# A change to a kernel

A Trainium2 kernel in raw Bass. Each change is traced through the code before it is run; then its result is given, and at the end why.

## The inputs

From the reference program:

~~~python
D_MODEL = 1024
BATCH = 1
SEQ = 512
DEPTH = 2
CHUNK = 64
Q_BLOCK = 128
N_MIXERS = 2
SB_HEADS = 16
SB_HEAD_DIM = D_MODEL // SB_HEADS
DIFF_HEADS = 8
DIFF_HEAD_DIM = D_MODEL // (2 * DIFF_HEADS)
DIFF_V_DIM = 2 * DIFF_HEAD_DIM
ROPE_THETA = 500000.0
ROT_DIM = DIFF_HEAD_DIM // 4
D_FF = -(-8 * D_MODEL // (3 * 256)) * 256
EPS = 1e-6
NEG_INF = -1e30
N_SB = (DEPTH + 1) // 2
N_DIFF = DEPTH // 2
DEPTH_2 = 1
NORM_EPS = 1e-6
POOL_WINDOWS = (2, 4, 8, 16)
POOL_GROUPS = 4
POOL_WIDTH = D_MODEL // 2
POOL_GROUP_DIM = POOL_WIDTH // POOL_GROUPS
ATTN_HEADS = 8
ATTN_HEAD_DIM = 64
ATTN_WIDTH = ATTN_HEADS * ATTN_HEAD_DIM
SSD_HEAD_DIM = 64
SSD_WIDTH = D_MODEL
SSD_HEADS = SSD_WIDTH // SSD_HEAD_DIM
SSD_GROUPS = 2
SSD_STATE = 128
SSD_CONV = 4
SSD_CHUNK = 128
SSD_CONV_CH = SSD_WIDTH + 2 * SSD_GROUPS * SSD_STATE
N_BRANCH = 3
FFN_DIM = 2816
FFN_CONV = 3
IN_TOTAL = sum(IN_SPLITS)
_drawn_inputs = setup_inputs
def setup_inputs(seed=0):
    out = dict(first_inputs(seed))
    for name, value in second_inputs(seed + 1).items():
        if name != "x":
            out[name + "_2"] = value
    return out
def setup_inputs(seed=0):
    import zlib
    import numpy as np
    out = dict(_drawn_inputs(seed))
    spreads = {}
    factors = {'q_norm': 4.804,
     'k_norm': 4.826,
     'lambda_k1': 175.104,
     'lambda_q2': 6.997,
     'lambda_k2': 8.0,
     'sub_norm': 4.884,
     'norm_mix_2': 4.574,
     'ssd_conv_b_2': 6.147,
     'ssd_norm_2': 23.5,
     'norm_ffn_2': 6.045,
     'ffn_conv_b_2': 6.19,
     'norm_final_2': 25.535,
     'lambda_q1': 64.0,
     'ssd_d_2': 64.0,
     'pool_scale_2': 2.715}
    for name, (base, spread) in spreads.items():
        noise = np.random.default_rng([zlib.crc32(name.encode()), seed]).standard_normal(out[name].shape)
        drawn = base * np.exp(spread * noise) if base else spread * noise
        out[name] = jnp.asarray(drawn.astype(out[name].dtype))
    for name, factor in factors.items():
        out[name] = (out[name] * factor).astype(out[name].dtype)
    return out
~~~

## The kernel

This version passes the check below. Parts that the changes do not touch are left out, as marked.

~~~python
import numpy as np
import concourse.bass as bass
from concourse import mybir
from contextlib import ExitStack
P = 128
SEQ = 512
DM = 1024
KT = DM // P
DFF = 2816
FT = DFF // P
NB = SEQ // P
HIDE = -float(2 ** 100)
# ... lines 13 to 18 left out
TABLES = ["ident", "ones", "ones64"]
# ... lines 20 to 34 left out
def shape_tables():
    k, q = np.arange(P)[:, None], np.arange(P)[None, :]
    t = {
# ... lines 38 to 40 left out
        "ones": np.ones((P, P)),
# ... lines 42 to 49 left out
    for n, name in enumerate(TABLES):
        out[:, n * P:(n + 1) * P] = t[name]
    for n, name in enumerate(EXACT + MASKS):
        out[:, T_EXACT + n * P:T_EXACT + (n + 1) * P] = t[name]
    for g, w in enumerate(POOL_WINDOWS):
# ... lines 55 to 66 left out
class At:
    def __init__(self, first, reg=None, step=0):
        self.first, self.reg, self.step = first, reg, step
    def __add__(self, k):
        return At(self.first + k, self.reg, self.step)
    def of(self, times, plus=0):
        k = times * self.first + plus
        return k if self.reg is None else self.reg * (times * self.step) + k
    @property
    def slot(self):
        return self.first % 2
    def half(self):
        return At(self.first // 2, self.reg, self.step // 2)
    def ds(self, size=1):
        return bass.ds(self.of(size), size)
    def ds_from(self, first):
        return bass.ds(self.of(1, first), 1)
    def scale(self, m):
        return At(self.first * m, self.reg, self.step * m)
# ... lines 86 to 93 left out
def by_two(eng, pairs, fn, first=0):
    looped = pairs - first > 4
    if looped:
        with eng.Fori(0, (pairs - first) // 2 - 1) as i:
            fn(At(first, i, 2), False)
            fn(At(first + 1, i, 2), False)
    for n in range(pairs - 2 if looped else first, pairs):
# ... lines 101 to 103 left out
def three_blocks(nc, tables, x, positions, attn_norm, w_in, w_out, q_norm, k_norm, lambda_q1, lambda_k1,
# ... lines 105 to 111 left out
    U_POOL, U_FD, U_FOX, U_BC, U_SSD, U_MRG = 200, 204, 205, 217, 221, 237
    U_WO += [285]
    UNITS = 361 if until == 3 else 100 * until
    V_QKV, V_WO, V_FF, V_DN = [0, 84], [24, 108, 253], [32, 116, 261], [76, 160, 305]
    V_POOL, V_FD, V_FOX, V_BC, V_SSD, V_MRG = 168, 172, 173, 185, 189, 205
    R_INIT, R_WO, R_DN = 0, [8, 24, 40], [16, 32, 48]
    G_AFTER_WO, G_AFTER_DN = [R_FNORM, R_FNORM + 8, R_FNORM2], [R_ANORM + 8, R_MNORM, R_FINAL]
    ctx = ExitStack()
    with ctx:
        def sem(name):
            return ctx.enter_context(nc.semaphore(name))
# ... lines 123 to 139 left out
        sq = fixed("sq", [P, SEQ])
        sq_sum = fixed("sq_sum", [P, SEQ])
# ... lines 142 to 159 left out
        pos_i, turn, whole = new("pos_i", [P, SEQ], i32), new("turn", [P, SEQ]), new("whole", [P, SEQ])
# ... lines 161 to 179 left out
        q_sq, q_rs, q_n, q_c = (new(f"q_{k}", [P, SEQ]) for k in ("sq", "rs", "n", "c"))
# ... lines 181 to 186 left out
        o_sq, o_rs, o_n = (new(f"o_{k}", [P, SEQ]) for k in ("sq", "rs", "n"))
# ... lines 188 to 243 left out
        out_tok = new("out_tok", [P, NB, DM])
        new = place(105 * 1024)
        rs_tok = new("rs_tok", [P, NB])
# ... lines 247 to 256 left out
        lin = [ctx.enter_context(nc.psum_tensor(f"lin{s}", [P, SEQ], f32)) for s in range(2)]
        S2 = [ctx.enter_context(nc.psum_tensor(f"S{s}", [P, 2, SEQ], f32)) for s in range(2)]
        S = [S2[s // 2][:, s % 2, :] for s in range(4)]
        ob = ctx.enter_context(nc.psum_tensor("ob", [P, SEQ], f32))
        misc = ctx.enter_context(nc.psum_tensor("misc", [P, SEQ], f32))
        second_half = (ob, lin[(V_DN[2] + KT - 2) % 2], lin[(V_DN[2] + KT - 1) % 2], misc)
        def table(name):
            n = TABLES.index(name)
            return tab[:, n * P:(n + 1) * P]
# ... lines 266 to 282 left out
        sq_ready, sq_sums = sem("sq_ready"), sem("sq_sums")
        x_sq = sem("x_sq")
        ss_done = sem("ss_done")
        rs_ready = sem("rs_ready")
        resid = sem("resid")
        stored = sem("stored")
# ... lines 289 to 306 left out
        mg_sig, mg_step, fin_step, fin_tr = sem("mg_sig"), sem("mg_step"), sem("fin_step"), sem("fin_tr")
        fin_first, fin_second = sem("fin_first"), sem("fin_second")
# ... lines 309 to 312 left out
        def out_bank(l, f):
            return {2: (misc, S[0])[l], 3: (S[0], S[1])[l]}.get(f, lin[(V_WO[l] + f) % 2])
# ... lines 315 to 318 left out
        def _(sp):
            N_SETUP = [0]
            def setup(dst, src, to=setup_in):
                sp.dma_start(dst, src).then_inc(to, 16)
                N_SETUP[0] += 1
            def load(u, w, col, kt0=0, kts=KT):
                sp.wait_ge(lo_ready, u.of(1, 1))
                if kts == 4:
                    sp.sem_inc(sp_turn, 1)
                sp.dma_start(raw[u.slot][:, 0:kts, :], kview(w)[:, kt0:kt0 + kts, bass.ds(col, P)])\
                  .then_inc(raw_in[u.slot], 16)
            sp.dma_start(tab[:, :], tables[:, 0:T_EXACT]).then_inc(tab_in, 16)
            sp.dma_start(rows[0][R_ANORM:R_ANORM + 16, :], attn_norm.rearrange("l (k p) -> (l k) p", p=P)).then_inc(tab_in, 16)
            for c, x_c in enumerate(x_in):
                k = slice(2 * P * c, 2 * P * c + 2 * P)
                sp.dma_start(x_tok[:, :, k], x[0].rearrange("(b p) d -> p b d", p=P)[:, :, k]).then_inc(x_c, 16)
# ... lines 335 to 355 left out
            for n, v in enumerate((lambda_q1, lambda_k1, lambda_q2, lambda_k2)):
# ... lines 357 to 363 left out
            def qkv(layer, pairs, w, u0, cols):
                def one(n, last=None, loaded=0):
                    for j, c in enumerate(cols[loaded:], loaded):
# ... lines 367 to 370 left out
                by_two(sp, pairs, one, 0 if u0 else 2)
            def tiles(n, w, u0):
                def one(f, last=None):
                    load(f + u0, w, f.of(P))
                by_two(sp, n, one)
            def gate_up(wg, cg, wu, cu, u0):
# ... lines 377 to 379 left out
                by_two(sp, FT, one)
            def down(w, u0):
# ... lines 382 to 385 left out
                by_two(sp, KT, one)
# ... lines 387 to 391 left out
            if until == 3:
                w2 = w_in_2[0]
                for g in range(4):
                    load(At(U_POOL + g), w2, P * g)
                u = At(U_FD)
                sp.wait_ge(lo_ready, u.of(1, 1))
                for c, x0, n, s_in in ((0, X_F, 8, fd_in), (32, X_DT, 16, raw_in[u.slot])):
                    sp.dma_start(raw[u.slot][:, :, c:c + n], kview(w2)[:, :, x0:x0 + n]).then_inc(s_in, 16)
                qkv(2, 4, w2, U_FOX, (X_Q, X_Q + 512, X_Q + 1024))
                for t in range(4):
                    load(At(U_BC + t), w2, X_BC + P * BC_TILES[t])
                for n in range(KT):
                    load(At(U_SSD + 2 * n), w2, X_XS + P * n)
                    load(At(U_SSD + 2 * n + 1), w2, X_Z + P * n)
                def merge_tile(f, last=None):
                    for b, (w, kts) in enumerate(((p_pool_2, 4), (p_attn_2, 4), (p_ssd_2, KT))):
                        load(f.scale(6) + (U_MRG + 2 * b), w2, f.of(P, X_GATE + DM * b))
                        load(f.scale(6) + (U_MRG + 2 * b + 1), w[0], f.of(P), 0, kts)
                by_two(sp, KT, merge_tile)
                tiles(KT, w_out_2[0], U_WO[2])
                gate_up(ffn_up_2[0], 0, ffn_up_2[0], DFF, U_FF[2])
                down(ffn_down_2[0], U_DN[2])
                for b in range(NB):
                    sp.wait_ge(fin_first, b + 1)
                    sp.wait_ge(fin_second, b + 1)
                    sp.dma_start(out[0, P * b:P * b + P, :], out_tok[:, b, :]).then_inc(stored, 16)
                sp.wait_ge(stored, 64)
                return
            sp.wait_ge(resid, 3 * (R_DN[until - 1] + 8))
            sp.dma_start(out.rearrange("o (k p) t -> p (o k) t", p=P), xT[:, :, :]).then_inc(stored, 16)
            sp.wait_ge(stored, 16)
        @block.scalar
        def _(act):
            act.sem_inc(sq_ready, CREDIT)
            act.sem_inc(sb_w, CREDIT)
            act.sem_inc(df_ors, CREDIT)
            def hi(u):
                act.wait_ge(raw_in[u.slot], u.half().of(16, 16))
                act.wait_ge(lin_done, u.of(1, 1))
                act.activation(w_hi[u.slot][:, :, :], raw[u.slot][:, :, :], ACT.Copy).then_inc(hi_ready, 1)
            def squares(v, r):
                act.wait_ge(evac, v.of(1, 1 + CREDIT))
                act.wait_ge(sq_sums, r.of(1, 2))
                act.activation(sq[:, :], xt[r.slot][:, :], ACT.Square).then_inc(sq_ready, 1)
            def token_scale(n, u=None):
                if u is not None:
                    hi(At(u + 1))
                if n:
                    act.wait_ge(ss_done, n)
                act.activation(rsB[:, :], misc[:, :], ACT.Ln, scale=1.0 / DM, bias=eps_col).then_inc(rs_ready, 1)
                act.wait_ge(rs_ready, 2 * n + 1)
                act.activation(rsB[:, :], rsB[:, :], ACT.Exp, scale=-0.5).then_inc(rs_ready, 1)
            def rotary_and_exps():
                act.wait_ge(prep, PREP_TURN)
                act.activation(sinT[:, :], turn[:, :], ACT.Sin).then_inc(prep_act, 1)
                act.activation(whole[:, :], turn[:, :], ACT.Abs).then_inc(prep_act, 1)
# ... lines 448 to 450 left out
                act.preload_act_table_set("natural_log_exp_and_others")
# ... lines 452 to 493 left out
            def differential(u0, v0):
                def exps(n, i):
                    N = P * (i + 1)
                    act.wait_ge(df_max, n.of(12, 3 * i + 3))
                    for m in range(2):
                        act.activation(prob[i % 2][m][:, 0:N], S[2 * (i % 2) + m][:, 0:N], ACT.Exp,
# ... lines 500 to 503 left out
                def qk_scale(n, j):
                    rs = q_inv[n.slot][:, :, :] if j else q_rs[:, :]
                    sums = S[0][:, 0:2 * NB].rearrange("p (b m) -> p b m", m=2) if j else ob[:, :]
# ... lines 507 to 510 left out
                def keep_turned(n, i):
# ... lines 512 to 514 left out
                    act.activation(diffT[:, 0:i + 1, P * i:P * i + P],
                                   misc[:, 0:P * (i + 1)].rearrange("p (j c) -> p j c", c=P), ACT.Copy).then_inc(df_copied, 1)
                def values(n):
                    act.wait_ge(df_vtr, n.of(1, 1))
                    act.activation(vt[n.slot][:, :, :], misc[:, :].rearrange("p (b c) -> p b c", b=NB), ACT.Copy)\
                       .then_inc(df_vt, 1)
                def out_norm(n):
# ... lines 522 to 524 left out
                    act.activation(o_rs[:, :], S[2][:, :], ACT.Ln, scale=1.0 / P, bias=eps_col).then_inc(df_ors, 1)
# ... lines 526 to 566 left out
            def residual_begun(u0, v0, r0):
                def squares_of(f):
                    act.wait_ge(evac, v0 + f + 1 + CREDIT)
                    act.wait_ge(sq_sums, r0 + f + 2)
                    act.activation(sq[:, :], xT[:, f, :], ACT.Square).then_inc(sq_ready, 1)
# ... lines 572 to 588 left out
            def swiglu(u0, v0):
                def one(f, last, first=False):
                    if not first:
# ... lines 592 to 613 left out
            def forgetting():
# ... lines 615 to 620 left out
                def keep(n, i):
# ... lines 622 to 625 left out
                    act.activation(fprobT[:, :, 0:i + 1, P * i:P * i + P],
                                   S2[i % 2][:, :, 0:P * (i + 1)].rearrange("p a (j c) -> p a j c", c=P),
                                   ACT.Copy).then_inc(fx_copied, 1)
                def values(n):
                    act.wait_ge(fx_vtr, n + 1)
                    act.activation(fvt[n % 2][:, :, :], misc[:, :].rearrange("p (b c) -> p b c", b=NB), ACT.Copy)\
# ... lines 632 to 649 left out
            def bc_tiles():
                for t in range(4):
                    if t == 2:
                        hi(At(U_SSD))
                    act.wait_ge(cv_step, 4 * t + 4)
                    if t == 2:
                        act.wait_ge(bc_tr, 2)
                    act.activation((Bf, CT[0], Bf, CT[1])[t][:, :], conv[:, :], ACT.Silu).then_inc(cv_silu, 1)
            def ssd():
                def silu_x(n):
                    act.wait_ge(cv_step, 16 + 4 * n + 4)
                    act.activation(xs[n % 2][:, :], conv[:, :], ACT.Silu).then_inc(cv_silu, 1)
                def silu_z(n):
                    act.wait_ge(evac, V_SSD + 2 * n + 2 + CREDIT)
                    act.activation(zs[n % 2][:, :], z_raw[:, :], ACT.Silu).then_inc(sd_z, 1)
                def group_log(g):
                    act.wait_ge(sd_gs, 4 * g + 4)
                    act.activation(grs[g][:, :], S[3][:, :], ACT.Ln, scale=1.0 / 512, bias=eps_col).then_inc(sd_grs, 1)
                def group_root(g):
                    act.wait_ge(sd_grs, 2 * g + 1)
                    act.activation(grs[g][:, :], grs[g][:, :], ACT.Exp, scale=-0.5).then_inc(sd_grs, 1)
                hi(At(U_SSD + 1))
                silu_x(0)
                hi(At(U_SSD + 2))
                silu_z(0)
                for n in range(KT):
                    hi(At(U_SSD + 2 * n + 3))
                    for a in range(2):
                        act.wait_ge(sd_dec, 2 * n + a + 1)
                        act.activation(E[a][:, :], S[a][:, :], ACT.Exp).then_inc(sd_E, 1)
                    for a in range(2):
                        for c in range(NB):
                            k = slice(P * c, P * c + P)
                            act.activation(L[a][:, k], S[a][:, k], ACT.Relu, scale=-1.0,
                                           bias=cT[:, c, 2 * n + a:2 * n + a + 1]).then_inc(sd_gap, 1)
                        act.wait_ge(sd_gap, NB * (2 * n + a + 1))
                        act.activation(L[a][:, :], L[a][:, :], ACT.Exp, scale=-1.0).then_inc(sd_L, 1)
                    if n == 5:
                        group_root(0)
                    if n < KT - 1:
                        silu_x(n + 1)
                    hi(At(U_SSD + 2 * n + 4))
                    if n < KT - 1:
                        silu_z(n + 1)
                    else:
                        act.wait_ge(evac, V_MRG + 1 + CREDIT)
                        act.activation(g_sig[1][:, :], m_sum[:, :], ACT.Sigmoid).then_inc(mg_sig, 1)
                        hi(At(U_MRG + 3))
                    act.wait_ge(sd_out, 2 * n + 2)
                    act.wait_ge(sd_gs, n)
                    act.activation(y_sq[:, :], y_raw[:, n, :], ACT.Square).then_inc(sd_sq, 1)
                    if n == 4:
                        group_log(0)
                group_log(1)
                group_root(1)
            def merge():
                def one(f, last, first=False):
                    for b in range(3):
                        if first and b == 0:
                            continue
                        if not (first and b == 1):
                            hi(f.scale(6) + (U_MRG + 2 * b + 1))
                        hi(f.scale(6) + (U_MRG + 2 * b + 2))
                        act.wait_ge(evac, f.of(6, V_MRG + 2 * b + 1 + CREDIT))
                        act.activation(g_sig[b % 2][:, :], g_raw[b % 2][:, :], ACT.Sigmoid).then_inc(mg_sig, 1)
                        if first and b == 1:
                            for n in range(4, KT):
                                act.wait_ge(sd_post, POST_SCALED[n])
                                act.activation(ys_hi[:, n, :], y_raw[:, n, :], ACT.Copy).then_inc(sd_hi, 1)
# ... lines 719 to 721 left out
            def conv_swiglu(u0):
                def one(f, last, first=False):
                    if not first:
# ... lines 725 to 731 left out
            act.preload_act_table_set("natural_log_exp_and_others")
            act.wait_ge(tab_in, 32)
            eps_col = tab[:, T_EPS:T_EPS + 1]
            for f in range(KT):
# ... lines 736 to 738 left out
                act.activation((sq, sq_sum)[f % 2][:, :], xT[:, f, :], ACT.Square).then_inc(sq_ready, 1)
                if f == 0:
                    act.wait_ge(vec_ready, 1)
                act.activation(h_hi[:, f, :], xT[:, f, :], ACT.Copy, scale=vec[:, R_ANORM + f:R_ANORM + f + 1]).then_inc(x_hi, 1)
# ... lines 743 to 747 left out
            for l in range(min(until, 2)):
# ... lines 749 to 756 left out
                residual(U_DN[l], 3, V_DN[l], R_DN[l], end)
                act.preload_act_table_set("natural_log_exp_and_others")
                token_scale(2 * l + 2, None if end else (U_QKV[1], U_POOL)[l])
            if until == 3:
                for k in range(1, 4):
                    if k == 3:
                        act.wait_ge(fd_in, 16)
                    hi(At(U_POOL + 1 + k))
                forget_and_dt()
                forgetting()
                bc_tiles()
                ssd()
                merge()
                residual(U_WO[2], 1, V_WO[2], R_WO[2])
                token_scale(5, U_FF[2])
                conv_swiglu(U_FF[2])
                act.preload_act_table_set("natural_log_exp_and_others")
                residual(U_DN[2], 3, V_DN[2], R_DN[2], True)
                act.wait_ge(ss_done, 6)
                act.activation(rs_tok[:, :], misc[:, 0:16 * NB:16], ACT.Ln, scale=1.0 / DM, bias=eps_col).then_inc(rs_ready, 1)
                act.wait_ge(rs_ready, 13)
                act.activation(rs_tok[:, :], rs_tok[:, :], ACT.Exp, scale=-0.5).then_inc(rs_ready, 1)
                act.wait_ge(rs_ready, 14)
                for b in range(NB):
                    act.wait_ge(fin_tr, b + 1)
                    act.activation(out_tok[:, b, 0:SEQ], S[b][:, :], ACT.Copy, scale=rs_tok[:, b:b + 1]).then_inc(fin_first, 1)
        @block.vector
        def _(dve):
            dve.sem_inc(evac, CREDIT)
            dve.sem_inc(lo_ready, CREDIT)
            dve.sem_inc(sq_sums, 1 + KT)
            for one_ahead in (sb_o, mg_step):
                dve.sem_inc(one_ahead, 1)
            dve.sem_inc(df_o, 3)
            LIN0 = 1 + CREDIT
            def leave(v, u):
                dve.wait_ge(lin_done, u.of(1, LIN0))
            def split(u):
                dve.wait_ge(hi_ready, u.of(1, 1))
                dve.tensor_tensor(w_lo[u.slot][:, :, :], raw[u.slot][:, :, :], w_hi[u.slot][:, :, :].bitcast(f32),
                                  ALU.subtract).then_inc(lo_ready, 1)
            def keep_row(l, f):
                w = (U_WO[l] + f) % 2
                dve.tensor_copy(w7_hi[f][:, :], w_hi[w][:, KT - 1, :].bitcast(f32)).then_inc(wo_row, 1)
                dve.tensor_copy(w7_lo[f][:, :], w_lo[w][:, KT - 1, :].bitcast(f32)).then_inc(wo_row, 1)
# ... lines 802 to 808 left out
            def residual_rest(v, f, r, gain, last):
# ... lines 810 to 818 left out
                if not last:
                    dve.wait_ge(sq_ready, r.of(1, 1 + CREDIT))
                    dve.wait_ge(sq_sums, r.of(1, 2))
                    dve.tensor_tensor(sq_sum[:, :], sq_sum[:, :], sq[:, :], ALU.add).then_inc(sq_sums, 1)
            def residual(v0, u0, r0, gain, per=1):
                if r0 > KT:
                    dve.wait_ge(ss_done, r0 // KT - 1)
                dve.memset(sq_sum[:, :], 0.0).then_inc(sq_sums, 1)
# ... lines 827 to 837 left out
            def residual_begun(l, gain):
                v0, u0, r0 = At(V_WO[l]), At(U_WO[l]), At(R_WO[l])
                if l:
                    dve.wait_ge(ss_done, R_WO[l] // KT - 1)
                dve.memset(sq_sum[:, :], 0.0).then_inc(sq_sums, 1)
# ... lines 843 to 848 left out
                def rest(f):
                    g = vec[:, gain + f:gain + f + 1]
                    r = (r0 + f).first
# ... lines 852 to 856 left out
                    if f < KT - 1:
                        dve.wait_ge(sq_ready, r + 1 + CREDIT)
                        dve.wait_ge(sq_sums, r + 2)
                        dve.tensor_tensor(sq_sum[:, :], sq_sum[:, :], sq[:, :], ALU.add).then_inc(sq_sums, 1)
# ... lines 861 to 877 left out
            def stick_breaking(u0, v0):
# ... lines 879 to 884 left out
                def values(n):
                    dve.wait_ge(sb_vtr, n.of(1, 1))
                    dve.tensor_copy(vt[n.slot][:, :, :], misc[:, :].rearrange("p (b c) -> p b c", b=NB))\
# ... lines 888 to 934 left out
                dve.wait_ge(rs_ready, 2)
# ... lines 936 to 946 left out
            def differential(u0, v0):
                def maxima(n, i):
                    s = Steps(dve, df_max, n.scale(12) + 3 * i)
                    dve.wait_ge(df_z, n.of(4, i + 1))
                    for m in range(2):
                        s.did(dve.tensor_reduce(dmax[:, i % 2, m:m + 1], S[2 * (i % 2) + m][:, 0:P * (i + 1)], AX.X, ALU.max))
# ... lines 953 to 1066 left out
            def pooling():
# ... lines 1068 to 1079 left out
                for g, w in enumerate(POOL_WINDOWS):
# ... lines 1081 to 1153 left out
            def dt_tokens():
                dve.wait_ge(fd_tr, 1)
                dve.tensor_copy(dtT[:, :, :, :], misc[:, 0:P].rearrange("p (k c h) -> p k c h", k=2, c=NB)).then_inc(fd_kept, 1)
                dve.tensor_copy(cT[:, :, :], misc[:, P:P + 64].rearrange("p (c h) -> p c h", c=NB)).then_inc(fd_kept, 1)
# ... lines 1158 to 1218 left out
            def bc_tiles():
# ... lines 1220 to 1227 left out
                for g in range(2):
                    if g:
                        causal_conv(8 + BC_TILES[3], At(V_BC + 3), At(U_BC + 3), 3)
                        causal_conv(0, At(V_SSD), At(U_SSD), 4)
                        split(At(U_SSD + 1))
                    dve.wait_ge(bc_tr, 2 * g + 1)
                    dve.tensor_copy(Bt[g][:, :, :], misc[:, :].rearrange("p (b c) -> p b c", b=NB)).then_inc(bc_kept, 1)
                    dve.wait_ge(bc_tr, 2 * g + 2)
                    dve.tensor_tensor(CB[g][:, :].rearrange("p (c l) -> p c l", c=NB),
                                      S[0][:, :].rearrange("p (c l) -> p c l", c=NB),
                                      table_r("keep_ssd").bitcast(f32).unsqueeze(1).to_broadcast([P, NB, P]),
                                      ALU.mult).then_inc(bc_kept, 1)
                    if g == 0:
                        split(At(U_SSD))
            def ssd():
                def x_tile(n):
                    causal_conv(n, At(V_SSD + 2 * n), At(U_SSD + 2 * n), 4 + n)
                def z_tile(n):
                    v = At(V_SSD + 2 * n + 1)
                    leave(v, At(U_SSD + 2 * n + 1))
                    dve.wait_ge(sd_z, n)
                    dve.tensor_tensor(z_raw[:, :], lin[v.slot][:, :], rsB[:, :], ALU.mult).then_inc(evac, 1)
                def x_tokens(n):
                    dve.wait_ge(sd_tr, n + 1)
                    x4 = misc[:, :].rearrange("p (c a d) -> p c a d", c=NB, a=2)
                    for k, dst in enumerate((xd, xdd)):
# ... lines 1254 to 1256 left out
                def states(n):
                    s = Steps(dve, sd_h, At(5 * n))
                    dve.wait_ge(sd_st, n + 1)
                    s.did(dve.tensor_copy(state[:, 0, :], S[2][:, 0:P]))
                    for c in (1, 2):
                        s.settle()
                        for a in range(2):
                            k = slice(64 * a, 64 * a + 64)
                            s.did(dve.scalar_tensor_tensor(state[:, c, k], state[:, c - 1, k], E[a][:, P * c + P - 1:P * c + P],
                                                           S[2][:, P * c + 64 * a:P * c + 64 * a + 64], ALU.mult, ALU.add))
                split(At(U_SSD + 2))
                x_tokens(0)
                z_tile(0)
                for n in range(KT):
                    g = n // 4
                    split(At(U_SSD + 2 * n + 3))
# ... lines 1273 to 1284 left out
                    split(At(U_SSD + 2 * n + 4))
# ... lines 1286 to 1414 left out
            def last_residual():
                dve.wait_ge(ss_done, R_DN[2] // KT - 1)
                dve.memset(sq_sum[:, :], 0.0).then_inc(sq_sums, 1)
                for f in range(KT):
                    v, r, u = At(V_DN[2] + f), At(R_DN[2] + f), At(U_DN[2] + 3 * f + 2)
                    split(u)
                    if f < KT - 1:
                        split(u + 1)
                    dve.wait_ge(sq_ready, r.of(1, 1))
                    leave(v, u)
                    dve.tensor_tensor(xt[r.slot][:, :], lin[v.slot][:, :], xT[:, f, :], ALU.add).then_inc(evac, 1)
                    dve.wait_ge(evac, v.of(1, LIN0))
                    dve.tensor_scalar(xT[:, f, :], xt[r.slot][:, :], vec[:, R_FINAL + f:R_FINAL + f + 1], None, ALU.mult)\
                       .then_inc(fin_step, 1)
                    if f < KT - 1:
                        dve.wait_ge(sq_ready, r.of(1, 1 + CREDIT))
                        dve.wait_ge(sq_sums, r.of(1, 2))
                        dve.tensor_tensor(sq_sum[:, :], sq_sum[:, :], sq[:, :], ALU.add).then_inc(sq_sums, 1)
                        split(u + 2)
            def final():
                dve.wait_ge(rs_ready, 14)
                for b in range(NB):
                    dve.wait_ge(fin_tr, NB + b + 1)
                    dve.tensor_scalar(out_tok[:, b, SEQ:DM], second_half[b][:, :], rs_tok[:, b:b + 1], None, ALU.mult)\
                       .then_inc(fin_second, 1)
            prep_steps = Steps(dve, prep, At(0))
            def prepare():
                s = prep_steps
                dve.wait_ge(setup_in, 16 * SETUPS)
                dve.tensor_copy(masks[:, :], exact_in[:, len(EXACT) * P:]).then_inc(exact_done, 1)
                dve.tensor_copy(exact[:, :], exact_in[:, 0:len(EXACT) * P]).then_inc(exact_done, 1)
                s.did(dve.tensor_copy(turn[:, :], pos_i[:, :]))
                s.settle()
                s.did(dve.tensor_scalar(turn[:, :], turn[:, :], tab[:, T_FREQ:T_FREQ + 1], None, ALU.mult))
                s.settle()
                s.did(dve.tensor_scalar(whole[:, :], turn[:, :], float(1 / (2 * np.pi)), ROUND, ALU.mult, ALU.add))
                s.settle()
                s.did(dve.tensor_scalar(whole[:, :], whole[:, :], ROUND, None, ALU.subtract))
                for part in TWO_PI:
                    s.settle()
                    s.did(dve.scalar_tensor_tensor(turn[:, :], whole[:, :], -part, turn[:, :], ALU.mult, ALU.add))
                s.settle()
                s.did(dve.tensor_scalar(turn[:, :], turn[:, :], PI, -PI, ALU.min, ALU.max))
# ... lines 1458 to 1489 left out
            for f in range(KT):
                dve.wait_ge(x_tr, f + 1)
                dve.tensor_copy(xT[:, f, :], S[f % 4][:, :]).then_inc(x_kept, 1)
# ... lines 1493 to 1498 left out
            for l in range(min(until, 2)):
                if l:
                    dve.wait_ge(rs_ready, 4 * l + 2)
                (stick_breaking, differential)[l](U_QKV[l], V_QKV[l])
                residual_begun(l, G_AFTER_WO[l])
                dve.wait_ge(rs_ready, 4 * l + 4)
                swiglu(l, U_FF[l], V_FF[l])
                residual(V_DN[l], U_DN[l] + 2, R_DN[l], G_AFTER_DN[l], 3)
            if until == 3:
                dve.wait_ge(rs_ready, 10)
# ... lines 1509 to 1515 left out
                dve.wait_ge(rs_ready, 12)
# ... lines 1517 to 1520 left out
        def _(pe):
            pe.sem_inc(lin_done, CREDIT)
            pe.sem_inc(df_pv, 1)
            def product(u, v, hi, lo, k0=0, kts=KT, first=True, last=True, parts=(0, 1, 2), ks=None, late=None, free=None):
                acc, wh, wl = lin[v.slot][:, :], w_hi[u.slot], w_lo[u.slot]
                ks = range(kts) if ks is None else ks
                for part in parts:
                    if part == 0:
                        pe.wait_ge(hi_ready, u.of(1, 1))
                        if first:
                            pe.wait_ge(evac, v.of(1, 1) if free is None else free)
                    if part == 2:
                        pe.wait_ge(lo_ready, u.of(1, 1 + CREDIT))
                    for k in ks:
                        if late and part < 2 and k == kts - 1:
                            pe.wait_ge(late[0], late[1 + part])
                        ins = pe.matmul(acc, (wh, wh, wl)[part][:, k, :], (hi, lo, hi)[part][:, k0 + k, :],
                                        start=first and part == 0 and k == 0, stop=last and part == 2 and k == kts - 1)
                if 2 in parts and ks[-1] == kts - 1:
                    ins.then_inc(lin_done, 1)
            def sum_squares(r0):
                pe.wait_ge(sq_sums, r0 + KT + 1)
                pe.matmul(misc[:, :], table("ones"), sq_sum[:, :], start=True, stop=False)
                pe.wait_ge(sq_ready, r0 + KT + CREDIT)
                pe.matmul(misc[:, :], table("ones"), sq[:, :], start=False, stop=True).then_inc(ss_done, 1)
            def begin_out(l, f, parts, rows=range(KT - 1)):
                u, acc = At(U_WO[l] + f), out_bank(l, f)
                wh, wl = w_hi[u.slot], w_lo[u.slot]
                for part in parts:
                    if part == 0:
# ... lines 1551 to 1553 left out
                    if part == 2:
                        pe.wait_ge(lo_ready, u.of(1, 1 + CREDIT))
                    for k in rows:
                        ins = pe.matmul(acc[:, :], (wh, wh, wl)[part][:, k, :], (o_hi, o_lo, o_hi)[part][:, k, :],
                                        start=part == 0 and k == 0, stop=False, skip_group_check=True)
                if f < 2 and 2 in parts and KT - 2 in rows:
                    ins.then_inc(lin_done, 1)
            def end_out(l, late):
                k = KT - 1
                sem_o, o_hi_there, o_lo_there = late
                def row(f, part):
                    w = (U_WO[l] + f) % 2
                    if f < 2:
                        w_row = (w7_lo if part == 2 else w7_hi)[f][:, :]
                    else:
                        w_row = (w_lo if part == 2 else w_hi)[w][:, k, :]
                    return pe.matmul(out_bank(l, f)[:, :], w_row, (o_hi, o_lo, o_hi)[part][:, k, :], start=False, stop=part == 1,
                                     skip_group_check=True)
                pe.wait_ge(wo_row, 4 * l + 4)
                pe.wait_ge(sem_o, o_hi_there)
                for f in range(3):
                    for part in (0, 2):
                        row(f, part)
# ... lines 1577 to 1580 left out
                for part in (0, 2):
                    row(3, part)
                row(3, 1).then_inc(lin_done, 1)
            def stick_breaking(u0, v0, late):
                def scores(n, g):
# ... lines 1586 to 1592 left out
                    for a in range(2):
                        ins = pe.matmul(S2[g % 2][:, a, 0:P], mask("ident"), mask("hide_sb"), start=False, stop=True,
                                        skip_group_check=True)
                    ins.then_inc(sb_z, 1)
                def exponents(n, g):
                    j = NB - 1 - g
                    pe.wait_ge(sb_soft, n.of(SB_SOFT[NB], SB_SOFT[g + 1]))
                    for a in range(2):
                        for part in (soft_hi, soft_lo):
                            ins = pe.matmul(S2[g % 2][:, a, 0:SPAN[j]], table_r("neg_from"), part[:, a, OFF[j]:OFF[j] + SPAN[j]],
                                            start=False, stop=True, skip_group_check=True)
                    if g:
                        for a in range(2):
                            for part in (soft_hi, soft_lo):
                                ins = pe.matmul(S2[g % 2][:, a, P:SPAN[j]], table_r("neg_before"),
                                                part[:, a, OFF[j + 1]:OFF[j + 1] + SPAN[j + 1]],
                                                start=False, stop=True, skip_group_check=True)
                    ins.then_inc(sb_exp_in, 1)
                def weigh(n, g):
# ... lines 1612 to 1616 left out
                    for a in range(2):
                        cols = slice(64 * a, 64 * a + 64)
                        ins = pe.matmul(ob[cols, P * j:SEQ], vt[n.slot][:, j, cols], wgt[:, a, OFF[j]:OFF[j] + SPAN[j]],
                                        start=g == 0, stop=g == NB - 1, skip_group_check=True)
                    if g == NB - 1:
                        ins.then_inc(sb_pv, 1)
                def turn_values(n):
                    pe.wait_ge(evac, n.of(3, v0 + 3 + CREDIT))
                    pe.wait_ge(sb_vt, n.of(1))
                    for b in range(NB):
                        ins = pe.transpose(misc[:, b * P:(b + 1) * P], vf[:, b * P:(b + 1) * P], table("ident"))
# ... lines 1628 to 1686 left out
            def differential(u0, v0, late):
                def scores(n, i):
# ... lines 1689 to 1691 left out
                    for m in range(2):
                        rows_, dst = slice(64 * m, 64 * m + 64), S[2 * (i % 2) + m]
                        pe.matmul(dst[:, 0:N], qb[n.slot][rows_, P * i:P * i + P], kb[n.slot][rows_, 0:N], start=True, stop=True)
                    for m in range(2):
                        rows_ = slice(64 * m, 64 * m + 64)
                        ins = pe.matmul(S[2 * (i % 2) + m][:, N - 64:N], mask("hide_diff")[rows_, :],
                                        mask("ident")[rows_, 64 * m:64 * m + 1].to_broadcast([64, 64]), start=False, stop=True,
                                        skip_group_check=True)
                    ins.then_inc(df_z, 1)
                def turn_diff(n, i):
# ... lines 1702 to 1704 left out
                    for j in range(i + 1):
                        ins = pe.transpose(misc[:, P * j:P * j + P], diff[i % 2][:, P * j:P * j + P], table("ident"))
                    ins.then_inc(df_tr, 1)
                def qk_sum(n, j, ahead=True):
# ... lines 1709 to 1711 left out
                    if j == 0:
                        pe.matmul(ob[:, :], table("ones64"), q_sq[:, :], start=True, stop=True).then_inc(df_sum, 1)
                        return
                    for b in range(NB):
                        ins = pe.matmul(S[0][:, 2 * b:2 * b + 2], q_sq[:, P * b:P * b + P], table("ones64")[:, 0:P:64], start=True,
# ... lines 1717 to 1726 left out
                def turn_values(n, v_at):
                    pe.wait_ge(evac, v_at)
                    for b in range(NB):
                        ins = pe.transpose(misc[:, b * P:(b + 1) * P], vf[:, b * P:(b + 1) * P], table("ident"))
                    ins.then_inc(df_vtr, 1)
                def out_sum(n):
                    pe.wait_ge(df_osq, n.of(1, 1))
                    pe.wait_ge(df_p, n.of(8, 8))
                    pe.matmul(S[2][:, :], table("ones"), o_sq[:, :], start=True, stop=True).then_inc(df_osum, 1)
# ... lines 1736 to 1785 left out
                sum_squares(R_DN[0])
# ... lines 1787 to 1793 left out
            def residual(u0, v0, hi, lo, parts, late, begun=None):
                def one(f, last=None, late=None, ks=None):
                    for n, (k0, kts) in enumerate(parts):
# ... lines 1797 to 1815 left out
            def pooling(late):
# ... lines 1817 to 1819 left out
                for g in range(4):
                    product(At(U_POOL + g), At(V_POOL + g), h_hi, h_lo, late=None if g else late)
                    if g == 0:
                        sum_squares(R_DN[1])
# ... lines 1824 to 1827 left out
            def forgetting(last_mix):
                def linear(n, j, parts=(0, 1, 2)):
                    product(At(U_FOX + 3 * n + j), At(V_FOX + 3 * n + j), h_hi, h_lo, parts=parts)
                def turn_values(n):
# ... lines 1832 to 1834 left out
                    for b in range(NB):
                        ins = pe.transpose(misc[:, b * P:(b + 1) * P], fv[:, b * P:(b + 1) * P], table("ident"))
                    ins.then_inc(fx_vtr, 1)
                def scores(n, i):
# ... lines 1839 to 1845 left out
                    for a, (r, e) in enumerate(half):
                        pe.matmul(S2[i % 2][:, a, 0:N], table_r("pick")[r, 64 + e:65 + e].to_broadcast([64, P]), c_fox[r, 0:N],
                                  start=False, stop=True, skip_group_check=True)
                    for a in range(2):
                        ins = pe.matmul(S2[i % 2][:, a, P * i:N], mask("ident"), mask("hide_causal"), start=False,
                                        stop=True, skip_group_check=True)
                    ins.then_inc(fx_z, 1)
                def turn(n, i):
                    pe.wait_ge(fx_n, 3 * (4 * n + i) + 3)
                    for a in range(2):
                        for j in range(i + 1):
                            ins = pe.transpose(S2[i % 2][:, a, P * j:P * j + P], fprob[i % 2][:, a, P * j:P * j + P], table("ident"))
                    ins.then_inc(fx_tr, 1)
# ... lines 1859 to 1873 left out
                def turn_decays():
                    pe.wait_ge(fd_step, FD_ALL)
                    for k, src in enumerate((fd_z, fd_l, fd_c)):
                        for c in range(NB):
                            ins = pe.transpose(misc[:, 64 * k + 16 * c:64 * k + 16 * c + 16], src[32:48, P * c:P * c + P],
                                               table("ident")[32:48, 32:48])
                    ins.then_inc(fd_tr, 1)
                pe.wait_ge(fd_step, FD_FOX)
                for n in range(4):
# ... lines 1883 to 1892 left out
                    turn(n, 0)
                    turn(n, 1)
# ... lines 1895 to 1900 left out
                    turn(n, 2)
                    turn(n, 3)
# ... lines 1903 to 1906 left out
            def bc_tiles():
                def group(g):
                    pe.wait_ge(cv_silu, 2 * g + 2)
                    pe.wait_ge(bc_kept, 2 * g)
                    for b in range(NB):
                        ins = pe.transpose(misc[:, b * P:(b + 1) * P], Bf[:, b * P:(b + 1) * P], table("ident"))
                    ins.then_inc(bc_tr, 1)
                    for c in range(NB):
                        k = slice(P * c, P * c + P)
                        ins = pe.matmul(S[0][:, k], Bf[:, k], CT[g][:, k], start=True, stop=True)
# ... lines 1917 to 1919 left out
                product(At(U_SSD), At(V_SSD), h_hi, h_lo)
                group(1)
                product(At(U_SSD + 1), At(V_SSD + 1), h_hi, h_lo)
            def group_sum(n):
# ... lines 1924 to 1926 left out
                pe.matmul(S[3][:, :], table("ones"), y_sq[:, :], start=n % 4 == 0, stop=n % 4 == 3).then_inc(sd_gs, 1)
            def ssd():
                def turn_x(n):
                    pe.wait_ge(cv_silu, 4 + n + 1)
                    for b in range(NB):
                        ins = pe.transpose(misc[:, b * P:(b + 1) * P], xs[n % 2][:, b * P:(b + 1) * P], table("ident"))
# ... lines 1933 to 1935 left out
                for n in range(KT):
                    g = n // 4
                    for a in range(2):
                        r, e = slice(64 * a, 64 * a + 64), 2 * n + a
                        pick = table_r("pick")[r, e:e + 1]
                        pe.matmul(S[a][:, :], pick.to_broadcast([64, P]), c_ssd[r, :], start=True, stop=True).then_inc(sd_dec, 1)
                    product(At(U_SSD + 2 * n + 2), At(V_SSD + 2 * n + 2), h_hi, h_lo, parts=(0,))
                    pe.wait_ge(sd_xd, 2 * n + 2)
                    for c in range(3):
                        ins = pe.matmul(S[2][:, P * c:P * c + P], Bt[g][:, c, :], xdd[n % 2][:, c, :], start=True, stop=True)
                    ins.then_inc(sd_st, 1)
                    product(At(U_SSD + 2 * n + 2), At(V_SSD + 2 * n + 2), h_hi, h_lo, parts=(1, 2))
                    if n:
                        group_sum(n - 1)
                    if n < KT - 1:
                        product(At(U_SSD + 2 * n + 3), At(V_SSD + 2 * n + 3), h_hi, h_lo)
# ... lines 1952 to 1968 left out
            def merge():
                def one(f, last, first=False):
                    for b, (hi, lo, kts) in enumerate(((yp_hi, yp_lo, 4), (ya_hi, ya_lo, 4), (ys_hi, ys_lo, KT))):
                        u, v = f.scale(6) + (U_MRG + 2 * b), f.scale(6) + (V_MRG + 2 * b)
                        if first and b == 0:
                            continue
                        product(u, v, h_hi, h_lo, parts=(0,))
                        if first and b == 1:
                            group_sum(KT - 1)
                        product(u, v, h_hi, h_lo, parts=(1, 2))
                        if first and b == 2:
                            pe.wait_ge(sd_post, POST_HI)
                            pe.wait_ge(sd_hi, 4)
                            product(u + 1, v + 1, hi, lo, 0, kts, parts=(0,))
                            pe.wait_ge(sd_post, POST_ALL)
                            product(u + 1, v + 1, hi, lo, 0, kts, parts=(1, 2))
                        else:
                            product(u + 1, v + 1, hi, lo, 0, kts)
                one(At(0), False, True)
                one(At(1), False)
                by_two(pe, KT, one, 2)
            def final():
                def turn(b, half, bank):
                    for f in range(4 * half, 4 * half + 4):
                        c = P * (f % 4)
                        ins = pe.transpose(bank[:, c:c + P], xT[:, f, b * P:(b + 1) * P], table("ident"))
                    ins.then_inc(fin_tr, 1)
                pe.wait_ge(fin_step, 4)
                for b in range(NB):
                    turn(b, 0, S[b])
                pe.wait_ge(sq_sums, R_DN[2] + KT + 1)
                pe.wait_ge(sq_ready, R_DN[2] + KT + CREDIT)
                for b in range(NB):
                    for part, first in ((sq_sum, True), (sq, False)):
                        ins = pe.matmul(misc[:, 16 * b:16 * b + 16], part[:, P * b:P * b + P], table("ones")[:, 0:16], start=first,
                                        stop=not first)
                ins.then_inc(ss_done, 1)
                pe.wait_ge(fin_step, KT)
                for b in range(NB):
                    if b == 3:
                        pe.wait_ge(rs_ready, 13)
                    turn(b, 1, second_half[b])
            def x_squares(f):
                pe.wait_ge(sq_ready, f + 1 + CREDIT)
                pe.matmul(misc[:, :], table("ones"), (sq, sq_sum)[f % 2][:, :], start=f == 0, stop=f == KT - 1).then_inc(x_sq, 1)
            pe.wait_ge(tab_in, 32)
            pe.transpose(ob[:, 0:16], rows[0][0:16, :], table("ident")[0:16, 0:16]).then_inc(vec_tr, 1)
            for f in range(KT):
                if f % 2 == 0:
                    pe.wait_ge(x_in[f // 2], 16)
                if f >= 4:
                    pe.wait_ge(x_kept, f - 3)
                for b in range(NB):
                    ins = pe.transpose(S[f % 4][:, b * P:(b + 1) * P], x_tok[:, b, f * P:(f + 1) * P], table("ident"))
                ins.then_inc(x_tr, 1)
                if f > 1:
                    x_squares(f - 2)
            def turn_vectors():
                pe.wait_ge(rows_in, 16 * ROWS_IN)
                pe.wait_ge(vec_ready, 1)
                for n, m in enumerate((P, P, 51)):
                    pe.transpose(ob[:, n * P:n * P + m], rows[n][0:m, :], table("ident")[0:m, 0:m]).then_inc(vec_tr, 1)
# ... lines 2031 to 2033 left out
            for l in range(min(until, 2)):
                r = R_DN[l - 1] if l else R_INIT
# ... lines 2036 to 2045 left out
            if until < 3:
                sum_squares(R_DN[until - 1])
            if until == 3:
                pe.wait_ge(resid, 3 * (R_DN[1] + 7))
                last_mix = pooling(h_late(R_DN[1] + 8))
# ... lines 2051 to 2094 left out
~~~

## The check

Each version is built for the chip and then run in the instruction-level simulator with its race detector on. The run must end, and the outputs must be finite and agree with the reference within bounds. A version can fail by a data race, a semaphore race, a deadlock, NaN or inf, wrong values, a read of memory that it has not written, or a refusal by the build. The simulator fills memory that was never written with NaN and refuses most reads of bytes that still belong to an earlier tile.

## Change 1, to the kernel above

~~~diff
--- before.py
+++ after.py
@@ -411,11 +411,15 @@
                 tiles(KT, w_out_2[0], U_WO[2])
                 gate_up(ffn_up_2[0], 0, ffn_up_2[0], DFF, U_FF[2])
                 down(ffn_down_2[0], U_DN[2])
-                for b in range(NB):
-                    sp.wait_ge(fin_first, b + 1)
-                    sp.wait_ge(fin_second, b + 1)
+                for c in range(2):
+                    sp.wait_ge(fin_first, c + 1)
+                    sp.wait_ge(fin_second, c + 1)
+                    sp.dma_start(out[0, 0:P, SEQ * c:SEQ * c + SEQ], out_tok[:, 0, SEQ * c:SEQ * c + SEQ]).then_inc(stored, 16)
+                for b in range(1, NB):
+                    sp.wait_ge(fin_first, b + 2)
+                    sp.wait_ge(fin_second, b + 2)
                     sp.dma_start(out[0, P * b:P * b + P, :], out_tok[:, b, :]).then_inc(stored, 16)
-                sp.wait_ge(stored, 64)
+                sp.wait_ge(stored, 80)
                 return
             sp.wait_ge(resid, 3 * (R_DN[until - 1] + 8))
             sp.dma_start(out.rearrange("o (k p) t -> p (o k) t", p=P), xT[:, :, :]).then_inc(stored, 16)
@@ -778,7 +782,13 @@
                 act.activation(rs_tok[:, :], rs_tok[:, :], ACT.Exp, scale=-0.5).then_inc(rs_ready, 1)
                 act.wait_ge(rs_ready, 14)
                 for b in range(NB):
-                    act.wait_ge(fin_tr, b + 1)
+                    if b == 0:
+                        for c, bank in enumerate((S[0], second_half[0])):
+                            act.wait_ge(fin_tr, (1, 3)[c])
+                            act.activation(out_tok[:, 0, SEQ * c:SEQ * c + 256], bank[:, 0:256], ACT.Copy,
+                                           scale=rs_tok[:, 0:1]).then_inc(fin_first, 1)
+                        continue
+                    act.wait_ge(fin_tr, (1, 2, 4, 6)[b])
                     act.activation(out_tok[:, b, 0:SEQ], S[b][:, :], ACT.Copy, scale=rs_tok[:, b:b + 1]).then_inc(fin_first, 1)
         @block.vector
         def _(dve):
@@ -1434,7 +1444,13 @@
             def final():
                 dve.wait_ge(rs_ready, 14)
                 for b in range(NB):
-                    dve.wait_ge(fin_tr, NB + b + 1)
+                    if b == 0:
+                        for c, bank in enumerate((S[0], second_half[0])):
+                            dve.wait_ge(fin_tr, (1, 3)[c])
+                            dve.tensor_scalar(out_tok[:, 0, SEQ * c + 256:SEQ * c + SEQ], bank[:, 256:SEQ], rs_tok[:, 0:1], None,
+                                              ALU.mult).then_inc(fin_second, 1)
+                        continue
+                    dve.wait_ge(fin_tr, (3, 5, 7, 8)[b])
                     dve.tensor_scalar(out_tok[:, b, SEQ:DM], second_half[b][:, :], rs_tok[:, b:b + 1], None, ALU.mult)\
                        .then_inc(fin_second, 1)
             prep_steps = Steps(dve, prep, At(0))
@@ -1993,21 +2009,26 @@
                         c = P * (f % 4)
                         ins = pe.transpose(bank[:, c:c + P], xT[:, f, b * P:(b + 1) * P], table("ident"))
                     ins.then_inc(fin_tr, 1)
+                def token_sums(part, first):
+                    for b in range(NB):
+                        ins = pe.matmul(misc[:, 16 * b:16 * b + 16], part[:, P * b:P * b + P], table("ones")[:, 0:16], start=first,
+                                        stop=not first, skip_group_check=True)
+                    return ins
+                pe.wait_ge(sq_sums, R_DN[2] + KT + 1)
+                token_sums(sq_sum, True)
                 pe.wait_ge(fin_step, 4)
-                for b in range(NB):
-                    turn(b, 0, S[b])
-                pe.wait_ge(sq_sums, R_DN[2] + KT + 1)
+                turn(0, 0, S[0])
+                turn(1, 0, S[1])
                 pe.wait_ge(sq_ready, R_DN[2] + KT + CREDIT)
-                for b in range(NB):
-                    for part, first in ((sq_sum, True), (sq, False)):
-                        ins = pe.matmul(misc[:, 16 * b:16 * b + 16], part[:, P * b:P * b + P], table("ones")[:, 0:16], start=first,
-                                        stop=not first)
-                ins.then_inc(ss_done, 1)
+                token_sums(sq, False).then_inc(ss_done, 1)
                 pe.wait_ge(fin_step, KT)
-                for b in range(NB):
-                    if b == 3:
-                        pe.wait_ge(rs_ready, 13)
-                    turn(b, 1, second_half[b])
+                turn(0, 1, second_half[0])
+                turn(2, 0, S[2])
+                turn(1, 1, second_half[1])
+                turn(3, 0, S[3])
+                turn(2, 1, second_half[2])
+                pe.wait_ge(rs_ready, 13)
+                turn(3, 1, second_half[3])
             def x_squares(f):
                 pe.wait_ge(sq_ready, f + 1 + CREDIT)
                 pe.matmul(misc[:, :], table("ones"), (sq, sq_sum)[f % 2][:, :], start=f == 0, stop=f == KT - 1).then_inc(x_sq, 1)
~~~

### Trace

1. The diff, hunk by hunk.
 - SP tail: block 0 goes out as two DMAs of 512 columns, blocks 1 to 3 whole; waits on `fin_first`/`fin_second`, final `stored` 64 becomes 80.
 - ACT tail: block 0 becomes two copies of 256 columns, from `S[0]` and `second_half[0]` (`ob`), with `fin_tr` waits 1 and 3; blocks 1 to 3 wait for 2, 4, 6.
 - DVE `final`: block 0 becomes two `tensor_scalar` over columns 256:512 of the same banks; blocks 1 to 3 wait for 5, 7, 8.
 - PE `final`: new `token_sums`, all four `sq_sum` products first, the four `sq` products later, both into `misc[:, 0:64]`, with `skip_group_check=True`; the turns are reordered.

2. Does each output byte reach its DMA? Block 0, c=0: ACT writes `out_tok[:, 0, 0:256]`, DVE writes 256:512, each adding 1. SP waits for `fin_first` 1 and `fin_second` 1, then sends 0:512. For c=1 it waits for 2 and 2, and columns 512:768 and 768:1024 are in. For b=1 it waits for 3 and 3, for b=3 for 5 and 5. Each engine increments 2+3=5 times. Five DMAs give 80. The bookkeeping closes.

3. Are the `fin_tr` values right? PE order: turn(0,0)=1, turn(1,0)=2, turn(0,1)=3, turn(2,0)=4, turn(1,1)=5, turn(3,0)=6, turn(2,1)=7, turn(3,1)=8. ACT needs first halves 0..3 at 1, 2, 4, 6: matches. DVE needs second halves 1, 2, 3 at 5, 7, 8: matches. Block 0 needs 1 and 3: matches. The Trainium skill (TensorE: Matmul & The Clock Gate) states that matmuls start and complete in program order, so a count stands for all earlier turns.

4. Are the target banks free? V_DN[2]=305, KT=8: `second_half` = (`ob`, `lin[311 % 2]`=`lin[1]`, `lin[312 % 2]`=`lin[0]`, `misc`). `lin[1]` and `lin[0]` are read last by DVE for f=6 and f=7, before `fin_step` 7 and 8; PE waits `fin_step` KT=8 before the second halves. `S[2]` and `S[3]` are now written later than before. `misc` is overwritten by turn(3,1) after `rs_ready` 13, the Ln that reads `misc`. No overwrite of live data there.

5. Can PE deadlock? It waits `sq_sums` R_DN[2]+KT+1 = 57 first. The seed is 1+KT = 9; the running count rises by eight per residual (one memset and seven adds), and the last add, f=6, lands on the same value the old code waited for. That add comes after `fin_step` 7, so the later `fin_step` 4 wait is already met. `ss_done` then lets ACT run Ln (13) and Exp (14), while PE needs only 13 for its last turn. ACT and DVE need no turn before `rs_ready` 14. No cycle.

6. Does the early write of `misc` meet an older reader? The previous sum there is read by `token_scale(5)`, whose Exp gives `rs_ready` 12, and DVE waits for 12 before the later part. The final `sq_sums` value comes after that wait. PE reads `sq_sum` twice fewer conditions than nothing: no DVE write to `sq_sum` follows the f=6 add. `sq` is read only after `sq_ready` 56+CREDIT, the last Square. That closes the operands.

7. Two readers on `S[0]`: both ACT and DVE pass `rs_ready` 14 and `fin_tr` 1, then ACT reads `S[0][:, 0:256]` while DVE reads `S[0][:, 256:512]`. `S[0]` is one 2 KiB bank, all quadrants. Nothing orders the two reads. The same holds for `ob` after `fin_tr` 3. The Trainium skill (PSUM, bank collisions) says that reads by these two engines in one bank and quadrant collide even at disjoint columns. On the chip this is a fault. Whether the race detector counts two reads as a conflict cannot be settled from the code; no byte is written by either, so the values in simulation do not change. It stays open as a possible earlier failure.

8. Does each token sum still receive both parts? The old loop ran per b: `sq_sum` with `start=True`, then `sq` with `start=False`, closing one group before the next opened. The new order in `misc`:
 - b=0, `start=True`: clears the written bits of the whole bank, sets columns 0:16.
 - b=1, `start=True`: clears the whole bank again, 0:16 included, sets 16:32.
 - b=2: clears, sets 32:48.
 - b=3: clears, sets 48:64.
 After the fourth, only columns 48:64 have their bits set. The Trainium skill (PSUM, rule 2) states exactly this: a `first_mm` matmul clears bits over the full 2 KiB bank in the quadrants written, data left alone, and a later matmul without it overwrites where the bit is clear.

9. The second call, `token_sums(sq, False)`: b=0 writes columns 0:16 with bits clear, so it overwrites the `sq_sum` part. b=1 and b=2 do the same. b=3 finds bits set and adds. Do intervening instructions restore the bits? turn(0,0) and turn(1,0) go to `S[0]` and `S[1]`, other banks. So nothing restores them. The code itself relies on bank-wide clearing: `weigh` starts at `ob[cols, 384:512]` for g=0 and then lets g=1 write 256:512 with `start=False`, with 256:384 expected to be overwritten. `skip_group_check=True` on the new products removes the objection to open groups.

10. Effect on values: `sq_sum` holds squares of feature tiles 0 to 6, `sq` only tile 7. ACT reads `misc[:, 0:64:16]`, columns 0, 16, 32, 48. For blocks 0 to 2 the mean square covers 128 of 1024 features, still divided by 1024, so roughly an eighth. The reciprocal root is then near 2.8 times too large, and 384 of 512 output rows are scaled wrongly. The sums are positive, so Ln and Exp stay finite. Block 3 is correct.

11. Weighing: counts, DMAs and slots close. The lost partial sums of three token blocks occur on every schedule and give finite errors far beyond rounding. The shared-bank reads in step 7 are a possible earlier report, dependent on overlap and on the detector. The forecast is wrong values, with the bank conflict as the second candidate.

Verdict before the run: it gives wrong values (chance of passing: 3 in 100).

### Result

The version failed with a data race.

~~~text
PsumBankConflict: PSUM bank conflict (core 0): DVE READ(S0) and the earlier Activation READ(S0) both use PSUM bank 2, partitions 0-31, and nothing orders them: the earlier instruction is Activation instruction #1030 and engine DVE is only synchronized with Activation instructions through #1029.
Prior Instruction I-2927 : ACT Activation wait:S[fin_tr]>=1 out=[dt.float32@out_tok_193_set:[[4096, 128], [1, 256]]] in=[dt.float32@S0_set:[[1024, 128], [1, 256]], 0, dt.float32@rs_tok_194_set:[[4, 128], [1, 1]], 0] func=ActivationFunctionType.Copy  update:S[fin_first]++1
Current Instruction I-6230 : DVE TensorScalarPtr wait:S[fin_tr]>=1 out=[dt.float32@out_tok_193_set+256:[[4096, 128], [1, 256]]] in=[dt.float32@S0_set+256:[[1024, 128], [1, 256]], dt.float32@rs_tok_194_set:[[4, 128], [1, 1]]] op0=AluOpType.mult reverse0=False op1=AluOpType.bypass reverse1=False apply_transpose=False is_tensor_scalar_addr=False is_scalar_tensor_tensor=False is_tensor_tensor_scan=False negate_second_output=False  update:S[fin_second]++1
~~~

## Trying a fix

Step 7 found it: after `fin_tr` 1, Activation #1030 (I-2927) and DVE I-6230 read disjoint columns of S0, bank 2, unordered. Each bank needs one reader; `ob` repeats the slip. Steps 8 and 9 hold too: `token_sums` must clear the misc bank's written-bits once.

~~~diff
--- before.py
+++ after.py
@@ -412,11 +412,10 @@
                 gate_up(ffn_up_2[0], 0, ffn_up_2[0], DFF, U_FF[2])
                 down(ffn_down_2[0], U_DN[2])
-                for c in range(2):
-                    sp.wait_ge(fin_first, c + 1)
-                    sp.wait_ge(fin_second, c + 1)
+                for c, half_done in enumerate((fin_first, fin_second)):
+                    sp.wait_ge(half_done, 1)
                     sp.dma_start(out[0, 0:P, SEQ * c:SEQ * c + SEQ], out_tok[:, 0, SEQ * c:SEQ * c + SEQ]).then_inc(stored, 16)
                 for b in range(1, NB):
-                    sp.wait_ge(fin_first, b + 2)
-                    sp.wait_ge(fin_second, b + 2)
+                    sp.wait_ge(fin_first, b + 1)
+                    sp.wait_ge(fin_second, b + 1)
                     sp.dma_start(out[0, P * b:P * b + P, :], out_tok[:, b, :]).then_inc(stored, 16)
                 sp.wait_ge(stored, 80)
@@ -783,10 +782,4 @@
                 act.wait_ge(rs_ready, 14)
                 for b in range(NB):
-                    if b == 0:
-                        for c, bank in enumerate((S[0], second_half[0])):
-                            act.wait_ge(fin_tr, (1, 3)[c])
-                            act.activation(out_tok[:, 0, SEQ * c:SEQ * c + 256], bank[:, 0:256], ACT.Copy,
-                                           scale=rs_tok[:, 0:1]).then_inc(fin_first, 1)
-                        continue
                     act.wait_ge(fin_tr, (1, 2, 4, 6)[b])
                     act.activation(out_tok[:, b, 0:SEQ], S[b][:, :], ACT.Copy, scale=rs_tok[:, b:b + 1]).then_inc(fin_first, 1)
@@ -1445,10 +1438,4 @@
                 dve.wait_ge(rs_ready, 14)
                 for b in range(NB):
-                    if b == 0:
-                        for c, bank in enumerate((S[0], second_half[0])):
-                            dve.wait_ge(fin_tr, (1, 3)[c])
-                            dve.tensor_scalar(out_tok[:, 0, SEQ * c + 256:SEQ * c + SEQ], bank[:, 256:SEQ], rs_tok[:, 0:1], None,
-                                              ALU.mult).then_inc(fin_second, 1)
-                        continue
                     dve.wait_ge(fin_tr, (3, 5, 7, 8)[b])
                     dve.tensor_scalar(out_tok[:, b, SEQ:DM], second_half[b][:, :], rs_tok[:, b:b + 1], None, ALU.mult)\
@@ -2012,6 +1999,6 @@
                 def token_sums(part, first):
                     for b in range(NB):
-                        ins = pe.matmul(misc[:, 16 * b:16 * b + 16], part[:, P * b:P * b + P], table("ones")[:, 0:16], start=first,
-                                        stop=not first, skip_group_check=True)
+                        ins = pe.matmul(misc[:, 16 * b:16 * b + 16], part[:, P * b:P * b + P], table("ones")[:, 0:16],
+                                        start=first and b == 0, stop=not first, skip_group_check=True)
                     return ins
                 pe.wait_ge(sq_sums, R_DN[2] + KT + 1)
~~~

ACT alone reads `S[0]` and DVE alone reads `ob`; each column half of block 0 keeps its own DMA behind one increment. Both semaphores now end at 4, matching the later waits, and `stored` still reaches 80. One clearing matmul lets the other three `sq_sum` products overwrite clear bits and all four `sq` products add. The remaining risk is a left-out reader of `misc` before the earlier sums, or the open groups. Chance of passing: 90 in 100.

The patched version passed the check.

The run confirms that the patched version passes, with one reader per bank and one clearing product in `misc`; it was not run on a chip. The patch cures both faults and adds no wait. It gives up sharing each bank of block 0 between two engines, but keeps that block's two DMAs, the split token sums and the new turn order. No run tested the `misc` hunk alone, so its need is not proven by a run. "Each bank needs one reader" is stricter than the rule: two readers of one bank are allowed when a wait orders them or when they read different quadrants; one reader per bank is simply the way this patch meets it.

## Why change 1 failed

The deciding rule is on the Trainium skill's PSUM page: ScalarE and VectorE may not use one bank and quadrant at the same time, read against read included. Before the change, ACT's output copies read only `S[b]` and DVE's only `second_half[b]`, so the output copies of the two never shared a bank. On a chip the page measures overlapping reads, at disjoint columns too, raising `PSUM_COLLISION` with mostly wrong data.

The trace in hindsight. Step 7 found the exact pair and cited the right page, then wrote "Whether the race detector counts two reads as a conflict cannot be settled from the code". The run settles it: the check reports the pair as a data race. The missing order holds on every schedule, since neither reader waits for the other after their shared waits. Step 11 therefore ranked it wrongly as "dependent on overlap"; the conflict stopped the run before outputs were compared, so the forecast of wrong values missed.

Steps 8 to 10 describe a second fault, sound by the PSUM page for blocks 0 to 2, which the failing run did not get far enough to show. The patched version sets `start` only on the first `sq_sum` product. That one clears the bank's bits, the next three overwrite their own columns, and all four `sq` products then add. The split into two passes can stay.

In step 6, "twice fewer conditions than nothing" says nothing. The counts 57, 14, 80 and the turn order recount correctly.

To carry over. When a change lets ScalarE and VectorE read the same quadrant of one PSUM bank, look for an order between the two reads: a shared wait on the PE producer does not order them, and disjoint columns or read-only use do not excuse the pair. Different quadrants of the bank do.
